# A change to a kernel

A Trainium2 kernel in Tile. Each change is traced through the code before it is run; then its result is given, and at the end why.

## The inputs

From the reference program:

~~~python
D_MODEL = 1024
BATCH = 1
SEQ = 1024
DEPTH = 1
CHUNK = 64
P_DIM = 256
SB_HEAD_DIM = 64
SB_WIDTH = 3 * D_MODEL // 8
SB_HEADS = SB_WIDTH // SB_HEAD_DIM
SB_QBLOCK = 128
ML_HEADS = 4
ML_WIDTH = 3 * D_MODEL // 8
ML_HEAD_DIM = ML_WIDTH // ML_HEADS
CONV_K = 4
SGU_WIDTH = D_MODEL - SB_WIDTH - ML_WIDTH
SGU_GROUPS = 4
SGU_GROUP_DIM = SGU_WIDTH // SGU_GROUPS
SGU_BLOCK = 128
IN_SPLITS = (SB_WIDTH, SB_WIDTH, SB_WIDTH, ML_WIDTH, ML_WIDTH, ML_WIDTH, ML_WIDTH, ML_HEADS, ML_HEADS, SGU_WIDTH, SGU_WIDTH)
N_IN = 3 * SB_WIDTH + 4 * ML_WIDTH + 2 * ML_HEADS + 2 * SGU_WIDTH
N_GROUPS = 4
EXPERTS_PER_GROUP = 8
N_EXPERTS = N_GROUPS * EXPERTS_PER_GROUP
TOP_K = 2
D_EXPERT = D_MODEL // 4
MOE_BLOCK = 512
EPS = 1e-6
kernel_name = "hymba_style_sb_mlstm_gmlp_hmoe_ple"
F32 = jnp.float32
~~~

The reference program's inputs, by name, type and shape:

~~~text
x: float32 [1, 1024, 1024]
p: float32 [1, 1, 1024, 256]
norm1_g: float32 [1, 1024]
w_in: float32 [1, 1024, 3208]
conv_w: float32 [1, 4, 768]
conv_b: float32 [1, 768]
igate_b: float32 [1, 4]
fgate_b: float32 [1, 4]
mnorm_g: float32 [1, 384]
sb_out_g: float32 [1, 384]
sgu_ln_g: float32 [1, 256]
sgu_ln_b: float32 [1, 256]
sgu_w: float32 [1, 4, 128, 128]
sgu_b: float32 [1, 4, 128]
sgu_out_g: float32 [1, 256]
w_out: float32 [1, 1024, 1024]
norm2_g: float32 [1, 1024]
router_gw: float32 [1, 1024, 4]
router_gb: float32 [1, 4]
router_ew: float32 [1, 1024, 32]
router_eb: float32 [1, 32]
w_gate: float32 [1, 32, 1024, 256]
w_up: float32 [1, 32, 1024, 256]
w_down: float32 [1, 32, 256, 1024]
ple_norm_g: float32 [1, 1024]
ple_gate_w: float32 [1, 1024, 1024]
ple_proj_w: float32 [1, 256, 1024]
final_g: float32 [1024]
~~~

## The kernel

This version passes the check below. Parts that the changes do not touch are left out, as marked.

~~~python
import math
from contextlib import ExitStack
import concourse.bass as bass
import concourse.tile as tile
from concourse import mybir
from concourse.bass import ds
from concourse.masks import make_identity
from concourse._compat import with_exitstack
F32 = mybir.dt.float32
F16 = mybir.dt.float16
I32 = mybir.dt.int32
AF = mybir.ActivationFunctionType
OP = mybir.AluOpType
AX = mybir.AxisListType
PSUM = bass.MemoryType.PSUM
DRAM = bass.MemoryType.DRAM
P = 128
S = 1024
D = 1024
NT = S // P
KT = D // P
EPS = 1e-6
SW = 64.0
ISW = 1.0 / SW
HA = 6
DA = 64
WA = HA * DA
HM = 4
DM = 96
WM = HM * DM
WU = 256
NG = 4
CQA, CKA, CVA = 0, 384, 768
CQB, CKB, CVB, COB = 1152, 1536, 1920, 2304
CUC = 2696
NE = 32
EPG = 8
DE = 256
CAP = 128
BIG = 1 << 20
# ... lines 41 to 46 stand in the diff
                  router_gw, router_gb, router_ew, router_eb, w_gate, w_up, w_down,
                  ple_norm_g, ple_gate_w, ple_proj_w, final_g, out, dbg=None, stop=99):
    nc = tc.nc
    dbg = dbg or {}
    def pool(c, name, bufs=1, side="left", space=None):
        kw = {"space": space} if space is not None else {"side": side, "reuse_waits": "tile"}
        return c.enter_context(tc.tile_pool(name=name, bufs=bufs, **kw))
    const = pool(ctx, "const")
    dram = pool(ctx, "dram", space=DRAM)
    ps = pool(ctx, "ps", 1, space=PSUM)
    small = pool(ctx, "small", 4)
    jk = const.tile([P, D], F16, name="jk")
    turn = {}
    def bank(which, name, dt=F32, n=512):
        i = turn.get(which, 0)
        turn[which] = i + 1
        b = which[i % len(which)]
        return ps.tile([P, n], dt, tag="b" + b, name=name)
    def tap(name, view, src):
        if name in dbg:
            nc.sync.dma_start(view(dbg[name]), src)
    def rows(src, n):
        return bass.AP(tensor=src.tensor, offset=src.offset, ap=[[0, P], [1, n]])
    def rsq(ms, n, cnt, name, tag):
        a = small.tile([P, n], F32, name=name + "a", tag=tag + "a")
        nc.vector.tensor_scalar(a, ms, 1.0 / cnt, EPS, op0=OP.mult, op1=OP.add)
# ... lines 73 to 75 left out
    def rnorm(src, n, name, tag):
        ms = small.tile([P, 1], F32, name=name, tag=tag + "m")
        nc.scalar.activation(jk[:, :n], src, AF.Square, accum_out=ms)
        return rsq(ms, 1, n, name, tag)
    def split(hi, lo, src, scale):
        nc.scalar.activation(hi, src, AF.Copy, scale=scale)
        nc.vector.scalar_tensor_tensor(lo, src, scale, hi, op0=OP.mult, op1=OP.subtract)
    def mm3(o, a, w, first, last):
        nc.tensor.matmul(o, a[0], w[0], start=first, stop=False)
        nc.tensor.matmul(o, a[0], w[1], start=False, stop=False)
        nc.tensor.matmul(o, a[1], w[0], start=False, stop=last)
# ... lines 87 to 89 left out
    ident = const.tile([P, P], F32, name="ident")
    make_identity(nc, ident)
    identh = const.tile([P, P], F16, name="identh")
    nc.vector.tensor_copy(identh, ident)
    negm = const.tile([P, P], F16, name="negm")
    nc.vector.memset(negm, 0.0)
    nc.gpsimd.affine_select(negm, negm, pattern=[[-1, P]], compare_op=OP.is_gt, fill=-60000.0,
# ... lines 97 to 101 left out
    tri = const.tile([P, P], F16, name="tri")
# ... lines 103 to 105 left out
    ones = const.tile([P, P], F16, name="ones")
    nc.vector.memset(ones, 1.0)
    one1 = const.tile([P, 1], F32, name="one1")
    nc.vector.memset(one1, 1.0)
    gy = const.tile([P, D], F32, name="gy")
    COLS = const.tile([P, NT, P], F32, name="COLS")
    gates = const.tile([P, NT, 8], F32, name="gates")
    vec = const.tile([P, 64], F32, name="vec")
    zqk = dram.tile([2 * WM, S], F32, name="zqk")
    zvb = dram.tile([S, HM * (DM + 1)], F32, name="zvb")
    zob = dram.tile([S, WM], F32, name="zob")
    zyc = dram.tile([S, WU], F32, name="zyc")
    mxd = dram.tile([HM, S], F32, name="mxd")
    dcd = dram.tile([HM, NT], F32, name="dcd")
    hn2s = dram.tile([S, 2 * D], F16, name="hn2s")
    h2s = dram.tile([S, D], F32, name="h2s")
    pps = dram.tile([S, D], F32, name="pps")
    tab = dram.tile([S * NE, 4], I32, name="tab")
    ys = dram.tile([2 * S, D], F32, name="ys")
    cL = ExitStack()
    hp = pool(cL, "hT")
    hTh = hp.tile([P, KT, S], F16, name="hTh")
# ... lines 128 to 137 stand in the diff
            for c0, cn in cols:
# ... lines 139 to 146 stand in the diff
        for k in range(KT):
            a = [w[:, k, c0:c0 + m] for w in W]
            mm3(pz[:m], a, (hTh[:, k, sl], hTl[:, k, sl]), k == 0, k == KT - 1)
        return pz
    def projN(name, W, c0, n, t):
        pz = bank("012", name)
        sl = slice(t * P, t * P + P)
        for k in range(KT):
            mm3(pz[:, :n], (hTh[:, k, sl], hTl[:, k, sl]), [w[:, k, c0:c0 + n] for w in W], k == 0, k == KT - 1)
        return pz
    with ExitStack() as cx:
        xp = pool(cx, "xp", 3, "right")
        g1 = xp.tile([P, D], F32, name="g1", bufs=1)
        vrow = xp.tile([64, P], F32, name="vrow", bufs=1)
        nc.vector.memset(vrow, 0.0)
        for t in range(NT):
            xt = xp.tile([P, D], F32, name=f"x{t}", tag="x")
            nc.sync.dma_start(xt, x[0, t * P:(t + 1) * P, :])
            if t == 0:
                nc.scalar.dma_start(g1, rows(norm1_g, D))
                WV = load_w("wv", [(CVA, WA)])
            if t == 3:
                W0 = load_w("w0", [(CQA, P), (CKA, P)])
            r = rnorm(xt, D, f"r1_{t}", "n1")
            nc.vector.scalar_tensor_tensor(xt, xt, r, g1, op0=OP.mult, op1=OP.mult)
            for k0 in (0, 4):
                pt = bank("56", f"pt{t}{k0}")
                for k in range(4):
                    nc.tensor.transpose(pt[:, k * P:(k + 1) * P], xt[:, (k0 + k) * P:(k0 + k + 1) * P], ident)
                sl = slice(t * P, t * P + P)
                split(hTh[:, k0:k0 + 4, sl], hTl[:, k0:k0 + 4, sl], pt.rearrange("p (k t) -> p k t", t=P), 1.0)
        nc.scalar.dma_start(vrow[8:16], ple_norm_g[0].rearrange("(k c) -> k c", c=P))
        nc.scalar.dma_start(vrow[16:40], conv_w[0].rearrange("j (k c) -> (j k) c", c=P))
        nc.scalar.dma_start(vrow[40:46], conv_b[0].rearrange("(k c) -> k c", c=P))
        nc.scalar.dma_start(vrow[46:50], sgu_b[0])
        for src, o, n in ((sb_out_g, 0, WA), (mnorm_g, WA, WM), (sgu_out_g, WA + WM, WU)):
            nc.gpsimd.dma_start(gy[:, o:o + n], rows(src, n))
        pv = bank("56", "pvec")
        nc.tensor.transpose(pv[:, :64], vrow, ident[:64, :64])
        nc.vector.tensor_copy(vec, pv[:, :64])
    cR = ExitStack()
# ... lines 188 to 268 stand in the diff
    nc.gpsimd.dma_start(lb, rows(sgu_ln_b, WU))
    sw = up.tile([P, NG, P], F32, name="sw")
    nc.sync.dma_start(sw, sgu_w[0].rearrange("g t s -> t g s"))
    nc.vector.memset(sw[0:64, :, 64:128], 0.0)
    swT = up.tile([P, NG, P], F32, name="swT")
    pt = bank("012", "psw")
    for g in range(NG):
        nc.tensor.transpose(pt[:, g * P:(g + 1) * P], sw[:, g, :], ident)
    nc.vector.tensor_copy(swT, pt.rearrange("p (g t) -> p g t", t=P))
    def sgu(i, u, vt):
        st = u2.tile([P, NG, 6], F32, name=f"st{i}", tag="st")
        mv = u2.tile([P, NG, 2], F32, name=f"mv{i}", tag="mv")
        for g in range(NG):
            nc.vector.bn_stats(st[:, g], vt[:, g])
            nc.vector.bn_aggr(mv[:, g], st[:, g])
        r = rsq(mv[:, :, 1], NG, 1.0, f"rs{i}", "sv")
        vn = u2.tile([P, NG, 64], F32, name=f"vn{i}", tag="vn")
        for g in range(NG):
            nc.vector.tensor_scalar(vn[:, g], vt[:, g], mv[:, g, 0:1], r[:, g:g + 1], op0=OP.subtract, op1=OP.mult)
        vf = vn.rearrange("p g d -> p (g d)")
        nc.gpsimd.tensor_tensor(vf, vf, lg, op=OP.mult)
        nc.gpsimd.tensor_tensor(vf, vf, lb, op=OP.add)
        pm = bank("012", f"pm{i}")
        for g in range(NG):
            nc.tensor.matmul(pm[:, g * 64:(g + 1) * 64], swT[:, g], vn[:, g], start=True, stop=True)
        yc = u2.tile([P, WU], F32, name=f"yc{i}", tag="yc")
        for g in range(NG):
            gs = slice(g * 64, g * 64 + 64)
            nc.vector.scalar_tensor_tensor(yc[:, gs], pm[:, gs], vec[:, 46 + g:47 + g], u[:, gs],
                                           op0=OP.add, op1=OP.mult)
        r = rnorm(yc, WU, f"ru{i}", "su")
        nc.vector.scalar_tensor_tensor(yc, yc, r, gy[:, WA + WM:], op0=OP.mult, op1=OP.mult)
        nc.sync.dma_start(zyc[i * P:(i + 1) * P, :], yc)
        tap("y", lambda d: d[i * P:(i + 1) * P, WA + WM:], yc)
    WU2 = [load_w(f"wuv{a}", [(CUC + a * WU, WU)]) for a in range(2)]
    for i0 in (0, 4):
        uv = up.tile([P, 4, 2, WU], F32, name=f"uv{i0}", tag="uv")
        for i in range(4):
            pz = bank("012", f"puv{i0 + i}")
            sl = slice((i0 + i) * P, (i0 + i + 1) * P)
            for a in range(2):
                for k in range(KT):
                    mm3(pz[:, a * WU:(a + 1) * WU], (hTh[:, k, sl], hTl[:, k, sl]), [w[:, k, :WU] for w in WU2[a]],
                        k == 0, k == KT - 1)
            nc.scalar.activation(uv[:, i].rearrange("p a n -> p (a n)"), pz, AF.Copy, scale=ISW)
        nc.scalar.activation(uv, uv, AF.Gelu_apprx_tanh)
# ... lines 315 to 354 stand in the diff
            for tp in (2, 1, 0):
                nc.vector.scalar_tensor_tensor(ca, cx_[:, tp:tp + S], cw(tp), ca, op0=OP.mult, op1=OP.add)
            sg = cx_[:, 0:S]
            nc.vector.tensor_scalar(sg, ca, -1.0, ZCLAMP, op0=OP.mult, op1=OP.min)
            nc.scalar.activation(sg, sg, AF.Exp)
            nc.scalar.activation(sg, sg, AF.Ln, bias=one1)
# ... lines 361 to 367 stand in the diff
    wol = op_.tile([P, KT, D], F16, name="wol")
    for k0 in range(0, KT, 2):
        st = op_.tile([P, 2, D], F32, name=f"wos{k0}", tag="wos")
        nc.sync.dma_start(st, w_out[0, k0 * P:(k0 + 2) * P, :].rearrange("(k q) n -> q k n", q=P))
        split(woh[:, k0:k0 + 2], wol[:, k0:k0 + 2], st, SW)
    g2 = op_.tile([P, D], F32, name="g2")
    nc.gpsimd.dma_start(g2, rows(norm2_g, D))
    wrs = op_.tile([P, KT, 36], F32, name="wrs")
    nc.sync.dma_start(wrs[:, :, 0:4], router_gw[0].rearrange("(k q) n -> q k n", q=P))
    nc.sync.dma_start(wrs[:, :, 4:36], router_ew[0].rearrange("(k q) n -> q k n", q=P))
    wr = op_.tile([P, KT, 2, 36], F16, name="wr")
    split(wr[:, :, 0], wr[:, :, 1], wrs, SW)
# ... lines 380 to 382 left out
    fill = op_.tile([P, NE * S // P // 4, 4], I32, name="fill")
# ... lines 384 to 386 left out
        nc.gpsimd.dma_start(tab.rearrange("(a q r) c -> a q r c", q=P, a=4)[a], fill)
    wi = op_.tile([P, 4], F32, name="wi")
    nc.gpsimd.iota(wi, pattern=[[-1, 4]], base=4, channel_multiplier=0, allow_small_or_imprecise_dtypes=True)
    ei = op_.tile([P, NE], F32, name="ei")
    nc.gpsimd.iota(ei, pattern=[[1, NE]], base=0, channel_multiplier=0, allow_small_or_imprecise_dtypes=True)
    vals = op_.tile([P, NT, 2, 4], I32, name="vals")
    for k in range(2):
        nc.gpsimd.iota(vals[:, :, k, 0], pattern=[[P, NT]], base=0, channel_multiplier=1)
        nc.gpsimd.iota(vals[:, :, k, 1], pattern=[[P, NT]], base=k * S, channel_multiplier=1)
    nc.gpsimd.memset(vals[:, :, :, 3:4], 0)
    vf32 = vals.bitcast(F32)
# ... lines 398 to 451 stand in the diff
        sm = lambda n, name, dt=F32: small.tile([P, n], dt, name=f"{name}{t}", tag=name)
        gm = sm(1, "gm")
        nc.vector.tensor_reduce(gm, gl, axis=AX.X, op=OP.max)
        gx = sm(4, "gx")
        nc.vector.tensor_scalar(gx, gl, gm, None, op0=OP.subtract)
        gs = sm(1, "gs")
        nc.scalar.activation(gx, gx, AF.Exp, accum_out=gs)
        eq = sm(4, "eq")
        nc.vector.scalar_tensor_tensor(eq, gl, gm, wi, op0=OP.is_equal, op1=OP.mult)
        top = sm(1, "top")
        nc.vector.tensor_reduce(top, eq, axis=AX.X, op=OP.max)
        nc.vector.tensor_scalar(eq, eq, top, -1e30, op0=OP.is_lt, op1=OP.mult)
        em = sm(NE, "em")
        nc.vector.tensor_tensor(em.rearrange("p (g e) -> p g e", e=EPG), el.rearrange("p (g e) -> p g e", e=EPG),
                                eq.unsqueeze(2).to_broadcast([P, 4, EPG]), op=OP.add)
# ... lines 467 to 475 left out
        Mh = sm(NE, "Mh", F16)
        nc.vector.tensor_tensor(Mh, M[0], M[1], op=OP.add)
        pp_ = bank("2", f"ppos{t}")[:, :NE]
        nc.tensor.matmul(pp_, tri, Mh, start=True, stop=False)
        nc.tensor.matmul(pp_, ones, Macc, start=False, stop=True)
        nc.vector.tensor_tensor(Macc, Macc, Mh, op=OP.add)
        dx = sm(1, "dx")
        nc.vector.tensor_tensor(dx, mx[:, 1:2], mx[:, 0:1], op=OP.subtract)
        nc.scalar.activation(dx, dx, AF.Exp)
        dn = sm(1, "den")
        nc.vector.scalar_tensor_tensor(dn, dx, 1.0, gs, op0=OP.add, op1=OP.mult)
        nc.vector.reciprocal(dn, dn)
        nc.vector.tensor_scalar(vf32[:, t, 0, 2:3], dn, ISW, None, op0=OP.mult)
        nc.vector.scalar_tensor_tensor(vf32[:, t, 1, 2:3], dx, ISW, dn, op0=OP.mult, op1=OP.mult)
        slot = sm(NE, "slot")
        nc.vector.scalar_tensor_tensor(slot, pp_, float(NE), ei, op0=OP.mult, op1=OP.add)
# ... lines 492 to 496 left out
        for k in range(2):
            s_ = nc.gpsimd.indirect_dma_start(
                out=tab, out_offset=bass.IndirectOffsetOnAxis(ap=si[:, k:k + 1], axis=0),
# ... lines 500 to 502 left out
            sc.append(s_)
    cM = ExitStack()
    mp = pool(cM, "mp", 1, "right")
    m2 = pool(cM, "m2", 2, "right")
    o2 = pool(cM, "o2", 2, "right")
    DC = mp.tile([DM, HM, NT], F32, name="DC")
    nc.sync.dma_start(DC, bass.AP(tensor=dcd.tensor, offset=dcd.offset, ap=[[0, DM], [1, HM * NT]]).rearrange("p (h s) -> p h s", s=NT))
    Cst = mp.tile([DM, HM, DM + 1], F32, name="Cst")
    bc = lambda a, n: a.unsqueeze(2).to_broadcast([P, HM, n])
    def mlstm(c):
        sl = slice(c * P, c * P + P)
        qk = m2.tile([DM, 2 * HM, P], F32, name=f"qk{c}", tag="qk")
        nc.sync.dma_start(qk, zqk.rearrange("(a c) s -> c a s", c=DM)[:, :, sl])
        va = m2.tile([P, HM, DM + 1], F32, name=f"va{c}", tag="va")
        nc.sync.dma_start(va.rearrange("p h d -> p (h d)"), zvb[sl, :])
        sg = m2.tile([P, WM], F32, name=f"sg{c}", tag="sg")
        nc.sync.dma_start(sg, zob[sl, :])
        WT = m2.tile([P, HM, P], F32, name=f"WT{c}", tag="WT")
        nc.sync.dma_start(WT, bass.AP(tensor=mxd.tensor, offset=mxd.offset + c * P, ap=[[0, P], [S, HM], [1, P]]))
        for h in range(HM):
            nc.vector.scalar_tensor_tensor(WT[:, h], WT[:, h], COLS[:, c, h:h + 1], wmask, op0=OP.add, op1=OP.min)
        nc.scalar.activation(WT, WT, AF.Exp)
        pS = bank("3", f"pS{c}")
# ... lines 526 to 529 left out
        pn = bank("4", f"pn{c}")
        for h in range(HM):
            nc.tensor.matmul(pn[:, h * 97:(h + 1) * 97], Pm[:, h], va[:, h], start=True, stop=True)
        nd = m2.tile([P, HM, DM + 1], F32, name=f"nd{c}", tag="nd")
        v97 = lambda a: a[:, :HM * 97].rearrange("p (h d) -> p h d", d=97)
        if c:
            pi = bank("5", f"pi{c}")
            for h in range(HM):
                nc.tensor.matmul(pi[:, h * 97:(h + 1) * 97], qk[:, h], Cst[:, h], start=True, stop=True)
            nc.vector.tensor_tensor(nd, v97(pi), bc(COLS[:, c, 64:68], DM + 1), op=OP.mult)
            nc.vector.tensor_tensor(nd, nd, v97(pn), op=OP.add)
        else:
            nc.vector.tensor_copy(nd, v97(pn))
        if c < NT - 1:
            pk = bank("7", f"pkt{c}")
            for h in range(HM):
                nc.tensor.transpose(pk[:, h * DM:(h + 1) * DM], qk[:, HM + h], ident[:DM, :DM])
            kt = m2.tile([P, HM * DM], F32, name=f"kt{c}", tag="kt")
            nc.scalar.activation(kt, pk[:, :HM * DM], AF.Copy)
            vw = m2.tile([P, HM, DM + 1], F32, name=f"vw{c}", tag="vw")
            nc.gpsimd.tensor_tensor(vw, va, bc(COLS[:, c, 32:36], DM + 1), op=OP.mult)
            pc = bank("6", f"pcs{c}")
            for h in range(HM):
                nc.tensor.matmul(pc[:DM, h * 97:(h + 1) * 97], kt[:, h * DM:(h + 1) * DM], vw[:, h], start=True, stop=True)
            if c == 0:
                nc.vector.tensor_copy(Cst, v97(pc[:DM]))
            else:
                for h in range(HM):
                    nc.vector.scalar_tensor_tensor(Cst[:, h], Cst[:, h], DC[:, h, c:c + 1], pc[:DM, h * 97:(h + 1) * 97],
                                                   op0=OP.mult, op1=OP.add)
        dn = small.tile([P, HM], F32, name=f"dn{c}", tag="dn")
        nc.vector.scalar_tensor_tensor(dn, nd[:, :, DM], -1.0, COLS[:, c, 96:100], op0=OP.mult, op1=OP.max)
        nc.vector.tensor_tensor(dn, dn, nd[:, :, DM], op=OP.max)
        rd = small.tile([P, HM], F32, name=f"rd{c}", tag="rd")
        nc.vector.reciprocal(rd, dn)
        hh = m2.tile([P, HM, DM], F32, name=f"hh{c}", tag="hh")
        nc.vector.tensor_tensor(hh, nd[:, :, 0:DM], bc(rd, DM), op=OP.mult)
        tap("hb_raw", lambda d: d[c * P:(c + 1) * P, :].rearrange("q (h d) -> q h d", d=DM), hh)
        ms = small.tile([P, HM], F32, name=f"msm{c}", tag="ms4")
        jk = m2.tile([P, HM, DM], F32, name=f"jkm{c}", tag="jkm")
        nc.gpsimd.tensor_tensor(jk, hh, hh, op=OP.mult)
        nc.vector.tensor_reduce(ms, jk, axis=AX.X, op=OP.add)
        r = rsq(ms, HM, DM, f"rm{c}", "nm")
        nc.vector.tensor_tensor(hh, hh, bc(r, DM), op=OP.mult)
# ... lines 574 to 577 left out
    def out_proj(t, yb):
        sl = slice(t * P, t * P + P)
        yc = o2.tile([P, WU], F32, name=f"ycl{t}", tag="ycl")
        nc.sync.dma_start(yc, zyc[sl, :])
        tap("y", lambda d: d[sl, WA:WA + WM], yb)
        yT = o2.tile([P, 2, KT, P], F16, name=f"yT{t}", tag="yT")
        for a, y in enumerate((ya[:, t], yb)):
            pt = bank("7", f"yt{t}{a}")
            for b in range(3):
                nc.tensor.transpose(pt[:, b * P:(b + 1) * P], y[:, b * P:(b + 1) * P], ident)
            nc.tensor.transpose(pt[:, 3 * P:], yc[:, a * P:(a + 1) * P], ident)
            split(yT[:, 0, 4 * a:4 * a + 4], yT[:, 1, 4 * a:4 * a + 4], pt.rearrange("p (k t) -> p k t", t=P), 1.0)
        xt = o2.tile([P, D], F32, name=f"xr{t}", tag="xr")
        nc.sync.dma_start(xt, x[0, sl, :])
        h2 = o2.tile([P, D], F32, name=f"h2{t}", tag="h2")
        for nh in range(2):
            ns = slice(nh * 512, nh * 512 + 512)
            po = bank("01", f"po{t}{nh}")
            for j, k in enumerate(KMAP):
                mm3(po, (yT[:, 0, j], yT[:, 1, j]), (woh[:, k, ns], wol[:, k, ns]), j == 0, j == KT - 1)
            nc.vector.scalar_tensor_tensor(h2[:, ns], po, ISW, xt[:, ns], op0=OP.mult, op1=OP.add)
        nc.sync.dma_start(h2s[sl, :], h2)
        tap("h2", lambda d: d[sl, :], h2)
        r = rnorm(h2, D, f"ro{t}", "no")
        nc.vector.scalar_tensor_tensor(xt, h2, r, g2, op0=OP.mult, op1=OP.mult)
        hl = o2.tile([P, 2, D], F16, name=f"hl{t}", tag="hl")
        nc.scalar.activation(hl[:, 0], xt, AF.Copy)
        nc.gpsimd.tensor_tensor(hl[:, 1], xt, hl[:, 0], op=OP.subtract)
        nc.sync.dma_start(hn2s[sl, :], hl.rearrange("p a n -> p (a n)"))
        hT = o2.tile([P, 2, KT, P], F16, name=f"h2T{t}", tag="h2T")
        for a in range(2):
            pt = bank("2", f"h2t{t}{a}", F16, 1024)
            for k in range(KT):
                nc.tensor.transpose(pt[:, k * P:(k + 1) * P], hl[:, a, k * P:(k + 1) * P], identh)
            (nc.vector.tensor_copy if a else nc.scalar.copy)(hT[:, a], pt.rearrange("p (k t) -> p k t", t=P))
        pr = bank("2", f"pr{t}")[:, :72].rearrange("p (a n) -> p a n", a=2)
# ... lines 614 to 618 left out
        nc.vector.tensor_reduce(ls, pr.rearrange("p a n -> p n a"), axis=AX.X, op=OP.add)
        lt = small.tile([P, 36], F32, name=f"lt{t}", tag="lt")
        nc.vector.scalar_tensor_tensor(lt, ls, ISW, rb, op0=OP.mult, op1=OP.add)
        tap("lg", lambda d: d[sl, :], lt)
        route(t, lt)
    for c in range(NT):
# ... lines 625 to 628 left out
    pcn = bank("2", "pcn")[:, :NE]
# ... lines 630 to 632 left out
    nc.vector.tensor_reduce(mxc, cnt, axis=AX.X, op=OP.max)
# ... lines 634 to 637 left out
    cM.close()
    cO.close()
    cR.close()
    ysc = []
    def expert(e, wg, wu, wd, tb, xg, wst, wx):
        tbf = tb.bitcast(F32)
        gw = [wx.tile([P, KT, 2 * DE], F16, name=f"g{a}{e}", tag=f"g{a}") for a in "hl"]
        dw = [wx.tile([P, 2, D], F16, name=f"d{a}{e}", tag=f"d{a}") for a in "hl"]
        for a, w in enumerate((wg, wu)):
            st = wst.tile([P, KT, DE], F32, name=f"gst{e}{a}", tag="wst")
            nc.sync.dma_start(st, w.rearrange("(k q) n -> q k n", q=P))
            split(gw[0][:, :, a * DE:(a + 1) * DE], gw[1][:, :, a * DE:(a + 1) * DE], st, SW)
        st = wst.tile([P, 2, D], F32, name=f"dst{e}", tag="wst")
        nc.sync.dma_start(st, wd.rearrange("(k q) n -> q k n", q=P))
        split(dw[0], dw[1], st, SW)
        nc.gpsimd.indirect_dma_start(
            out=xg.rearrange("p a k n -> p (a k n)"), out_offset=None, in_=hn2s,
            in_offset=bass.IndirectOffsetOnAxis(ap=tb[:, 0:1], axis=0),
            bounds_check=S - 1, oob_is_err=False)
        xT = wx.tile([P, 2, KT, P], F16, name=f"xT{e}", tag="xT")
        for a in range(2):
            pt = bank("01", f"xt{e}{a}", F16, 1024)
            for k in range(KT):
                nc.tensor.transpose(pt[:, k * P:(k + 1) * P], xg[:, a, k], identh)
            (nc.vector.tensor_copy if a else nc.scalar.copy)(xT[:, a], pt.rearrange("p (k t) -> p k t", t=P))
        pg = bank("23", f"pg{e}")
# ... lines 664 to 666 left out
        nc.scalar.activation(sg_, pg[:, :DE], AF.Silu, scale=ISW)
        hm = wx.tile([P, DE], F32, name=f"hm{e}", tag="hm")
        nc.vector.scalar_tensor_tensor(hm, pg[:, DE:], ISW, sg_, op0=OP.mult, op1=OP.mult)
        ph = bank("4", f"ph{e}")
        for k in range(2):
            nc.tensor.transpose(ph[:, k * P:(k + 1) * P], hm[:, k * P:(k + 1) * P], ident)
        hT = wx.tile([P, 2, 2, P], F16, name=f"hT{e}", tag="hT")
        split(hT[:, 0], hT[:, 1], ph[:, :2 * P].rearrange("p (k t) -> p k t", t=P), 1.0)
        yo = wx.tile([P, D], F32, name=f"yo{e}", tag="yo")
        for nh in range(2):
            ns = slice(nh * 512, nh * 512 + 512)
            pd = bank("56", f"pd{e}{nh}")
            for k in range(2):
                mm3(pd, (hT[:, 0, k], hT[:, 1, k]), (dw[0][:, k, ns], dw[1][:, k, ns]), k == 0, k == 1)
            nc.scalar.activation(yo[:, ns], pd, AF.Copy, scale=tbf[:, 2:3])
        s_ = nc.gpsimd.indirect_dma_start(
            out=ys, out_offset=bass.IndirectOffsetOnAxis(ap=tb[:, 1:2], axis=0),
            in_=yo, in_offset=None, bounds_check=2 * S - 1, oob_is_err=False)
        for o in ysc if e != "o" else ():
            tc.declare_no_dep(s_.ins, o.ins, reason="distinct rows")
        ysc.append(s_)
    cP = ExitStack()
    c4 = ExitStack()
    wst = pool(c4, "wst", NWST)
    with ExitStack() as cp:
        pj = pool(cp, "pj", 2, "right")
        pw = [pj.tile([P, 2, D], F16, name=f"pj{a}", bufs=1) for a in "hl"]
        st = wst.tile([P, 2, D], F32, name="pjs", tag="wst")
        nc.sync.dma_start(st, ple_proj_w[0].rearrange("(k q) n -> q k n", q=P))
        split(pw[0], pw[1], st, SW)
        for t in range(NT):
            sl = slice(t * P, t * P + P)
# ... lines 699 to 728 left out
    for k0 in range(0, KT, 2):
        st = wst.tile([P, 2, D], F32, name=f"pgs{k0}", tag="wst")
# ... lines 731 to 752 left out
    for t in range(NT):
        sl = slice(t * P, t * P + P)
# ... lines 755 to 758 left out
        pq = g5.tile([P, D], F32, name=f"pq{t}", tag="pq")
# ... lines 760 to 767 left out
        for k0 in range(0, KT, 4):
            pt = bank("01", f"h3t{t}{k0}")
# ... lines 770 to 780 left out
        nc.gpsimd.tensor_tensor(gt, gt, pq, op=OP.mult)
# ... lines 782 to 792 left out
def kernel(**inputs):
# ... lines 794 to 800 left out
    for name in _INS:
        a = _np.ascontiguousarray(inputs[name])
        arrays[f"in_{name}_dram"] = a
        args.append(nc.dram_tensor(f"in_{name}_dram", a.shape, _mybir.dt.from_np(a.dtype), kind="ExternalInput").ap())
    for i, (shape, dtype) in enumerate(_OUTS):
        dt = _mybir.dt.from_np(_np.dtype(dtype))
        args.append(nc.dram_tensor(f"out_{i}_dram", shape, dt, kind="ExternalOutput").ap())
# ... lines 808 to 812 left out
~~~

## The check

Each version is built for the chip and then run in the instruction-level simulator with its race detector on. The run must end, and the outputs must be finite and agree with the reference within bounds. A version can fail by a data race, a semaphore race, a deadlock, NaN or inf, wrong values, a read of memory that it has not written, or a refusal by the build. The simulator fills memory that was never written with NaN and refuses most reads of bytes that still belong to an earlier tile. Tile gives a tile its slot at its first write; tiles of one tag take their slots in the order in which the code first writes them, while other ready work may be reordered; a deadlock over slots is found when the kernel is built.

## Change 1, to the kernel above

~~~diff
--- before.py
+++ after.py
@@ -41,6 +41,7 @@
 ZCLAMP = 40.0
 NB = WM + 8
 NWST = 6
+FOUR = {mybir.EngineType.PE, mybir.EngineType.Activation, mybir.EngineType.DVE, mybir.EngineType.Pool}
 @with_exitstack
 def hybrid_kernel(ctx, tc, x, p, norm1_g, w_in, conv_w, conv_b, igate_b, fgate_b, mnorm_g, sb_out_g,
                   sgu_ln_g, sgu_ln_b, sgu_w, sgu_b, sgu_out_g, w_out, norm2_g,
@@ -128,10 +129,11 @@
     hTl = hp.tile([P, KT, S], F16, name="hTl")
     wp = pool(cL, "wp", 2)
     ev = pool(cL, "ev", 2)
-    def load_w(name, cols):
+    def load_w(name, cols, defer=False):
         n = sum(c[1] for c in cols)
         wh = wp.tile([P, KT, NB], F16, name=name + "h", tag="wh")
         wl = wp.tile([P, KT, NB], F16, name=name + "l", tag="wl")
+        parts = []
         for k0 in range(0, KT, 4):
             st = wp.tile([P, 4, NB], F32, name=f"{name}s{k0}", tag="wst")
             o = 0
@@ -139,8 +141,10 @@
                 nc.sync.dma_start(st[:, :, o:o + cn],
                                   w_in[0, k0 * P:(k0 + 4) * P, c0:c0 + cn].rearrange("(k q) n -> q k n", q=P))
                 o += cn
-            split(wh[:, k0:k0 + 4, :n], wl[:, k0:k0 + 4, :n], st[:, :, :n], SW)
-        return wh, wl
+            parts.append((wh[:, k0:k0 + 4, :n], wl[:, k0:k0 + 4, :n], st[:, :, :n], SW))
+            if not defer:
+                split(*parts.pop())
+        return (wh, wl, parts) if defer else (wh, wl)
     def projT(name, W, c0, m, half):
         pz = bank("012", name)
         sl = slice(half * 512, half * 512 + 512)
@@ -188,81 +192,94 @@
     yap = pool(cR, "yap", 1, "right")
     ya = yap.tile([P, NT, WA], F32, name="ya")
     cA = ExitStack()
-    qkp = pool(cA, "qkp", 2, "right")
     vp = pool(cA, "vp", 1, "right")
     V = vp.tile([P, NT, HA, 2, DA], F16, name="V")
-    at = pool(cA, "at", 2, "right")
-    def proj_qk(j, W):
-        QH = qkp.tile([P, 2, S], F16, name=f"QH{j}", tag="QH")
-        QL = qkp.tile([P, 2, S], F16, name=f"QL{j}", tag="QL")
-        KS = qkp.tile([P, 2, S], F16, name=f"KS{j}", tag="KS")
+    def late(pend, fn):
+        for f in pend:
+            f()
+        pend[:] = [fn] if fn else []
+    def proj_qk(j, W, QK, pend):
+        QH, QL, KS = QK
         A, B = slice(0, 64), slice(64, 128)
-        for half in range(2):
-            sl = slice(half * 512, half * 512 + 512)
-            pq = projT(f"pq{j}{half}", W, 0, P, half)
+        def q_out(pq, sl):
             for q, R in ((0, A), (1, B)):
                 split(QH[R, q, sl], QL[R, q, sl], pq[R], ISW)
-            pk = projT(f"pk{j}{half}", W, P, P, half)
+            for T in (QH, QL):
+                nc.sync.dma_start(T[B, 0, sl], T[A, 0, sl])
+                nc.sync.dma_start(T[A, 1, sl], T[B, 1, sl])
+        def k_out(pk, sl):
             for q, R, O in ((0, A, B), (1, B, A)):
                 nc.scalar.activation(KS[R, q, sl], pk[R], AF.Copy, scale=ISW)
                 nc.vector.scalar_tensor_tensor(KS[O, q, sl], pk[R], ISW, KS[R, q, sl],
                                                op0=OP.mult, op1=OP.subtract)
-            for T in (QH, QL):
-                nc.sync.dma_start(T[B, 0, sl], T[A, 0, sl])
-                nc.sync.dma_start(T[A, 1, sl], T[B, 1, sl])
-        return QH, QL, KS
-    def attention(j, T):
-        QH, QL, KS = T
-        for q in range(2):
-            h = 2 * j + q
-            for i in range(NT):
-                n = (i + 1) * P
-                tsl = slice(i * P, i * P + P)
-                zc = at.tile([P, S], F32, name=f"zc{h}{i}", tag="zc")
-                sp = at.tile([P, S], F32, name=f"sp{h}{i}", tag="sp")
-                cc = at.tile([P, S], F32, name=f"cc{h}{i}", tag="cc")
-                for s0 in range(0, n, 512):
-                    m = min(512, n - s0)
-                    pz = bank("34", f"z{h}{i}{s0}")
-                    nc.tensor.matmul(pz[:, :m], QH[:, q, tsl], KS[:, q, s0:s0 + m], start=True, stop=False)
-                    last = s0 + m == n
-                    nc.tensor.matmul(pz[:, :m], QL[:, q, tsl], KS[:, q, s0:s0 + m], start=False, stop=not last)
-                    if last:
-                        nc.tensor.matmul(pz[:, m - P:m], identh, negm, start=False, stop=True)
-                    nc.vector.tensor_scalar(zc[:, s0:s0 + m], pz[:, :m], 0.125, ZCLAMP, op0=OP.mult, op1=OP.min)
-                nc.scalar.activation(sp[:, :n], zc[:, :n], AF.Exp)
-                nc.scalar.activation(sp[:, :n], sp[:, :n], AF.Ln, bias=one1)
-                nc.vector.tensor_tensor_scan(cc[:, :n][:, ::-1], one1.to_broadcast([P, n]), sp[:, :n][:, ::-1],
-                                             0.0, op0=OP.mult, op1=OP.add)
-                nc.gpsimd.tensor_tensor(zc[:, :n], zc[:, :n], cc[:, :n], op=OP.subtract)
-                nc.scalar.activation(cc[:, :n], zc[:, :n], AF.Exp)
-                pa = bank("7", f"av{h}{i}")[:, :P].rearrange("p (l d) -> p l d", l=2)
-                for s0 in range(0, i + 1, 4):
-                    m = min(4, i + 1 - s0)
-                    pt = bank("56", f"at{h}{i}{s0}")
-                    for b in range(m):
-                        nc.tensor.transpose(pt[:, b * P:(b + 1) * P], cc[:, (s0 + b) * P:(s0 + b + 1) * P], ident)
-                    ah = at.tile([P, 512], F16, name=f"ah{h}{i}{s0}", tag="ah")
-                    al = at.tile([P, 512], F16, name=f"al{h}{i}{s0}", tag="al")
-                    split(ah[:, :m * P], al[:, :m * P], pt[:, :m * P], 1.0)
-                    for b in range(m):
-                        sb = s0 + b
-                        nc.tensor.matmul(pa.rearrange("p l d -> p (l d)"), ah[:, b * P:(b + 1) * P],
-                                         V[:, sb, h].rearrange("p l d -> p (l d)"), start=(sb == 0), stop=False)
-                        nc.tensor.matmul(pa[:, 0, :], al[:, b * P:(b + 1) * P], V[:, sb, h, 0, :],
-                                         start=False, stop=(sb == i))
-                nc.vector.tensor_reduce(ya[:, i, h * DA:(h + 1) * DA], pa.rearrange("p l d -> p d l"),
-                                        axis=AX.X, op=OP.add)
+        for half in range(2):
+            sl = slice(half * 512, half * 512 + 512)
+            for i, f in ((0, q_out), (1, k_out)):
+                pz = projT(f"pq{j}{half}{i}", W, i * P, P, half)
+                late(pend, lambda f=f, pz=pz, sl=sl: f(pz, sl))
+                yield
+    def qk_tiles(j):
+        return [qkp.tile([P, 2, S], F16, name=f"{n}{j}", tag=n) for n in ("QH", "QL", "KS")]
+    class Step:
+        def __init__(self, QK, h, i):
+            self.QK, self.h, self.i, self.n = QK, h, i, (i + 1) * P
+        def scores(self):
+            QH, QL, KS = self.QK
+            h, i, n, q = self.h, self.i, self.n, self.h % 2
+            self.zc = at.tile([P, S], F32, name=f"zc{h}{i}", tag="zc", bufs=3)
+            self.sp = at.tile([P, S], F32, name=f"sp{h}{i}", tag="sp")
+            tsl = slice(i * P, i * P + P)
+            for s0 in range(0, n, 512):
+                m = min(512, n - s0)
+                pz = bank("34", f"z{h}{i}{s0}")
+                nc.tensor.matmul(pz[:, :m], QH[:, q, tsl], KS[:, q, s0:s0 + m], start=True, stop=False)
+                last = s0 + m == n
+                nc.tensor.matmul(pz[:, :m], QL[:, q, tsl], KS[:, q, s0:s0 + m], start=False, stop=not last)
+                if last:
+                    nc.tensor.matmul(pz[:, m - P:m], identh, negm, start=False, stop=True)
+                nc.vector.tensor_scalar(self.zc[:, s0:s0 + m], pz[:, :m], 0.125, ZCLAMP, op0=OP.mult, op1=OP.min)
+            nc.scalar.activation(self.sp[:, :n], self.zc[:, :n], AF.Exp)
+            nc.scalar.activation(self.sp[:, :n], self.sp[:, :n], AF.Ln, bias=one1)
+        def sums(self):
+            n, zc = self.n, self.zc
+            cc = at.tile([P, S], F32, name=f"cc{self.h}{self.i}", tag="cc")
+            nc.vector.tensor_tensor_scan(cc[:, :n][:, ::-1], one1.to_broadcast([P, n]), self.sp[:, :n][:, ::-1],
+                                         0.0, op0=OP.mult, op1=OP.add)
+            nc.gpsimd.tensor_tensor(zc[:, :n], zc[:, :n], cc[:, :n], op=OP.subtract)
+        def weights(self):
+            nc.scalar.activation(self.zc[:, :self.n], self.zc[:, :self.n], AF.Exp)
+        def turned(self):
+            h, i = self.h, self.i
+            self.a = []
+            for s0 in range(0, i + 1, 4):
+                m = min(4, i + 1 - s0)
+                pt = bank("56", f"at{h}{i}{s0}")
+                for b in range(m):
+                    nc.tensor.transpose(pt[:, b * P:(b + 1) * P], self.zc[:, (s0 + b) * P:(s0 + b + 1) * P], ident)
+                ah = at.tile([P, 512], F16, name=f"ah{h}{i}{s0}", tag="ah", bufs=4)
+                al = at.tile([P, 512], F16, name=f"al{h}{i}{s0}", tag="al", bufs=4)
+                split(ah[:, :m * P], al[:, :m * P], pt[:, :m * P], 1.0)
+                self.a += [(ah[:, b * P:(b + 1) * P], al[:, b * P:(b + 1) * P]) for b in range(m)]
+        def values(self):
+            h, i = self.h, self.i
+            pa = bank("7", f"av{h}{i}")[:, :P].rearrange("p (l d) -> p l d", l=2)
+            for sb, (ah, al) in enumerate(self.a):
+                nc.tensor.matmul(pa.rearrange("p l d -> p (l d)"), ah, V[:, sb, h].rearrange("p l d -> p (l d)"),
+                                 start=(sb == 0), stop=False)
+                nc.tensor.matmul(pa[:, 0, :], al, V[:, sb, h, 0, :], start=False, stop=(sb == i))
+            nc.vector.tensor_reduce(ya[:, i, h * DA:(h + 1) * DA], pa.rearrange("p l d -> p d l"),
+                                    axis=AX.X, op=OP.add)
+            if h == HA - 1:
+                r = rnorm(ya[:, i], WA, f"ra{i}", "na")
+                nc.vector.scalar_tensor_tensor(ya[:, i], ya[:, i], r, gy[:, 0:WA], op0=OP.mult, op1=OP.mult)
+                tap("y", lambda d: d[i * P:(i + 1) * P, 0:WA], ya[:, i])
     for t in range(NT):
         pz = projN(f"pv{t}", WV, 0, WA, t)
         src = pz[:, :WA].rearrange("p (h d) -> p h d", d=DA)
         split(V[:, t, :, 0, :], V[:, t, :, 1, :], src, ISW)
-    attention(0, proj_qk(0, W0))
-    for j in (1, 2):
-        W = load_w(f"w{j}", [(CQA + j * P, P), (CKA + j * P, P)])
-        attention(j, proj_qk(j, W))
-    up = pool(cA, "up", 1, "right")
-    u2 = pool(cA, "u2", 2, "right")
+    cU = ExitStack()
+    up = pool(cU, "up", 1, "right")
+    u2 = pool(cU, "u2", 2, "right")
     lg = up.tile([P, WU], F32, name="lng")
     nc.gpsimd.dma_start(lg, rows(sgu_ln_g, WU))
     lb = up.tile([P, WU], F32, name="lnb")
@@ -315,40 +332,36 @@
         tc.keep_in_program_order(nc.scalar.preload_act_table_set("natural_log_exp_and_others"))
         for i in range(4):
             sgu(i0 + i, uv[:, i, 0], uv[:, i, 1].rearrange("p (g d) -> p g d", g=NG))
-    cA.close()
-    for i in range(NT):
-        r = rnorm(ya[:, i], WA, f"ra{i}", "na")
-        nc.vector.scalar_tensor_tensor(ya[:, i], ya[:, i], r, gy[:, 0:WA], op0=OP.mult, op1=OP.mult)
-        tap("y", lambda d: d[i * P:(i + 1) * P, 0:WA], ya[:, i])
-    def proj_tok(nm, c0, n):
-        W = load_w("w" + nm, [(c0, n)])
+    cU.close()
+    qkp = pool(cA, "qkp", 2, "right")
+    at = pool(cA, "at", 2, "right")
+    gr = pool(cA, "gr", 1, "right")
+    def proj_ob(W, pend):
+        def ob_out(pz, t):
+            zr = ev.tile([P, HM * (DM + 1)], F32, name=f"zob{t}", tag="zr")[:, :WM]
+            nc.vector.tensor_scalar(gates[:, t, :], pz[:, WM:WM + 8], ISW, None, op0=OP.mult)
+            nc.vector.tensor_scalar(zr, pz[:, :WM], -ISW, ZCLAMP, op0=OP.mult, op1=OP.min)
+            nc.scalar.activation(zr, zr, AF.Exp)
+            nc.scalar.activation(zr, zr, AF.Ln, bias=one1)
+            nc.scalar.activation(zr, zr, AF.Exp, scale=-1.0)
+            nc.gpsimd.tensor_tensor(zr, zr, gy[:, WA:WA + WM], op=OP.mult)
+            nc.sync.dma_start(zob[t * P:(t + 1) * P, :], zr)
         for t in range(NT):
-            pz = projN(f"p{nm}{t}", W, 0, n, t)
-            zr = ev.tile([P, HM, DM + 1], F32, name=f"z{nm}{t}", tag="zr")
-            tsl = slice(t * P, t * P + P)
-            if nm == "vb":
-                nc.vector.memset(zr[:, :, DM:], 1.0)
-                nc.scalar.activation(zr[:, :, :DM], pz[:, :WM].rearrange("p (h d) -> p h d", h=HM), AF.Copy, scale=ISW)
-                nc.sync.dma_start(zvb[tsl, :], zr.rearrange("p h d -> p (h d)"))
-            else:
-                zf = zr.rearrange("p h d -> p (h d)")[:, :WM]
-                nc.vector.tensor_scalar(gates[:, t, :], pz[:, WM:WM + 8], ISW, None, op0=OP.mult)
-                nc.vector.tensor_scalar(zf, pz[:, :WM], -ISW, ZCLAMP, op0=OP.mult, op1=OP.min)
-                nc.scalar.activation(zf, zf, AF.Exp)
-                nc.scalar.activation(zf, zf, AF.Ln, bias=one1)
-                nc.scalar.activation(zf, zf, AF.Exp, scale=-1.0)
-                nc.gpsimd.tensor_tensor(zf, zf, gy[:, WA:WA + WM], op=OP.mult)
-                nc.sync.dma_start(zob[tsl, :], zf)
-    proj_tok("ob", COB, WM + 8)
-    for b, c0 in ((0, CQB), (1, CKB)):
-        W = load_w(f"wc{b}", [(c0, WM)])
-        for j in range(3):
-            jj = 3 * b + j
-            cx_ = ev.tile([P, S + 3], F32, name=f"cx{jj}", tag="cx", bufs=1)
-            nc.vector.memset(cx_[:, 0:3], 0.0)
-            for half in range(2):
-                pz = projT(f"pc{jj}{half}", W, j * P, P, half)
-                nc.scalar.activation(cx_[:, 3 + half * 512:3 + half * 512 + 512], pz, AF.Copy, scale=ISW)
+            pz = projN(f"pob{t}", W, 0, WM + 8, t)
+            late(pend, lambda pz=pz, t=t: ob_out(pz, t))
+            yield
+    def proj_vb(W, pend):
+        def vb_out(pz, t):
+            zr = ev.tile([P, HM, DM + 1], F32, name=f"zvb{t}", tag="zr")
+            nc.vector.memset(zr[:, :, DM:], 1.0)
+            nc.scalar.activation(zr[:, :, :DM], pz[:, :WM].rearrange("p (h d) -> p h d", h=HM), AF.Copy, scale=ISW)
+            nc.sync.dma_start(zvb[t * P:(t + 1) * P, :], zr.rearrange("p h d -> p (h d)"))
+        for t in range(NT):
+            pz = projN(f"pvb{t}", W, 0, WM, t)
+            late(pend, lambda pz=pz, t=t: vb_out(pz, t))
+            yield
+    def proj_conv(b, W, pend):
+        def conv(jj, cx_):
             ca = ev.tile([P, S], F32, name=f"ca{jj}", tag="ca")
             cw = lambda tp: vec[:, 16 + 6 * tp + jj:17 + 6 * tp + jj]
             nc.vector.tensor_scalar(ca, cx_[:, 3:], cw(3), vec[:, 40 + jj:41 + jj], op0=OP.mult, op1=OP.add)
@@ -361,7 +374,145 @@
             nc.scalar.activation(sg, sg, AF.Exp, scale=-1.0)
             nc.gpsimd.tensor_tensor(ca, ca, sg, op=OP.mult)
             nc.sync.dma_start(zqk[jj * P:(jj + 1) * P, :], ca)
-    proj_tok("vb", CVB, WM)
+        cxs = [None]
+        def cx_out(pz, half, jj):
+            if half == 0:
+                cxs[0] = ev.tile([P, S + 3], F32, name=f"cx{jj}", tag="cx", bufs=1)
+                nc.vector.memset(cxs[0][:, 0:3], 0.0)
+            cx_ = cxs[0]
+            nc.scalar.activation(cx_[:, 3 + half * 512:3 + half * 512 + 512], pz, AF.Copy, scale=ISW)
+            if half:
+                conv(jj, cx_)
+        for j in range(3):
+            jj = 3 * b + j
+            for half in range(2):
+                pz = projT(f"pc{jj}{half}", W, j * P, P, half)
+                late(pend, lambda pz=pz, half=half, jj=jj: cx_out(pz, half, jj))
+                yield
+    def gate_rows():
+        gb = gr.tile([HM, 2], F32, name="gb")
+        nc.sync.dma_start(gb[:, 0:1], igate_b.rearrange("o h -> h o"))
+        nc.sync.dma_start(gb[:, 1:2], fgate_b.rearrange("o h -> h o"))
+        ROWS = gr.tile([P, NT, P], F32, name="ROWS")
+        nc.gpsimd.memset(ROWS, 0.0)
+        g3 = ROWS[0:4]
+        li = g3.rearrange("p c l -> p (c l)")
+        lf = gr.tile([HM, S], F32, name="lf")
+        for q, dst in ((0, li), (1, lf)):
+            for half in range(2):
+                pt = bank("56", f"g{q}{half}")
+                for t4 in range(4):
+                    nc.tensor.transpose(pt[:HM, t4 * P:(t4 + 1) * P],
+                                        gates[:, half * 4 + t4, q * HM:(q + 1) * HM], ident)
+                nc.vector.tensor_scalar(dst[:, half * 512:half * 512 + 512], pt[:HM], gb[:, q:q + 1], None, op0=OP.add)
+                yield
+        ga = gr.tile([HM, S], F32, name="ga")
+        nc.scalar.activation(ga, lf, AF.Abs)
+        nc.scalar.activation(ga, ga, AF.Exp, scale=-1.0)
+        nc.scalar.activation(ga, ga, AF.Ln, bias=one1[:HM])
+        yield
+        nc.vector.scalar_tensor_tensor(lf, lf, 0.0, ga, op0=OP.min, op1=OP.subtract)
+        yield
+        mm = gr.tile([HM, 1 + S], F32, name="mmr")
+        nc.vector.memset(mm[:, 0:1], 0.0)
+        nc.vector.tensor_tensor_scan(mm[:, 1:], lf, li, 0.0, op0=OP.add, op1=OP.max)
+        yield
+        for c in range(NT):
+            sl = slice(c * P, c * P + P)
+            nc.vector.tensor_tensor_scan(ga[:, sl], one1[:HM].to_broadcast([HM, P]), lf[:, sl], 0.0, op0=OP.mult, op1=OP.add)
+        yield
+        r3 = lambda a: a.rearrange("p (c l) -> p c l", l=P)
+        nc.vector.tensor_tensor(g3, g3, r3(ga), op=OP.subtract)
+        yield
+        nmx = r3(lf)
+        nc.vector.tensor_tensor(nmx, r3(ga), r3(mm[:, 1:]), op=OP.subtract)
+        nc.sync.dma_start(mxd, nmx.rearrange("p c l -> p (c l)"))
+        yield
+        ti = r3(ga)
+        nc.vector.tensor_tensor(ti, g3, nmx[:, :, P - 1:P].to_broadcast([HM, NT, P]), op=OP.add)
+        yield
+        nc.scalar.activation(ROWS[32:36], ti, AF.Exp)
+        yield
+        nc.vector.tensor_tensor(ti, nmx, r3(mm[:, 0:S])[:, :, 0:1].to_broadcast([HM, NT, P]), op=OP.add)
+        yield
+        nc.scalar.activation(ti, ti, AF.Exp)
+        yield
+        nc.vector.tensor_copy(ROWS[64:68], ti)
+        nc.sync.dma_start(dcd, ti[:, :, P - 1])
+        yield
+        lsc = gr.tile([HM, 1], F32, name="lsc")
+        nc.vector.memset(lsc, 0.5 * math.log(DM))
+        nc.scalar.activation(ROWS[96:100], r3(mm[:, 1:]), AF.Exp, scale=-1.0, bias=lsc)
+        for c in range(NT):
+            pt = bank("56", f"rc{c}")
+            nc.tensor.transpose(pt[:, :P], ROWS[:, c, :], ident)
+            nc.vector.tensor_copy(COLS[:, c, :], pt[:, :P])
+            if c % 2:
+                yield
+    QKS = [qk_tiles(0)]
+    pend = []
+    for _ in proj_qk(0, W0, QKS[0], pend):
+        pass
+    late(pend, None)
+    def filler():
+        jobs = [("w1", [(CQA + P, P), (CKA + P, P)], lambda W: proj_qk(1, W, QKS[1], pend)),
+                ("wob", [(COB, WM + 8)], lambda W: proj_ob(W, pend)),
+                ("w2", [(CQA + 2 * P, P), (CKA + 2 * P, P)], lambda W: proj_qk(2, W, QKS[2], pend)),
+                ("wc0", [(CQB, WM)], lambda W: proj_conv(0, W, pend)),
+                ("wc1", [(CKB, WM)], lambda W: proj_conv(1, W, pend)),
+                ("wvb", [(CVB, WM)], lambda W: proj_vb(W, pend))]
+        W = load_w(jobs[0][0], jobs[0][1], True)
+        for p_ in W[2]:
+            split(*p_)
+        side = None
+        for n, (_, _, job) in enumerate(jobs):
+            if n in (0, 2):
+                QKS.append(qk_tiles(n // 2 + 1))
+            nxt = None
+            for g, _ in enumerate(job(W[:2])):
+                if g == 0 and n + 1 < len(jobs):
+                    nxt = load_w(jobs[n + 1][0], jobs[n + 1][1], True)
+                if g in (2, 3) and nxt:
+                    split(*nxt[2][g - 2])
+                if side:
+                    next(side, None)
+                yield
+            if n == 1:
+                late(pend, None)
+                side = gate_rows()
+            W = nxt
+        late(pend, None)
+        if side:
+            for _ in side:
+                pass
+        yield
+    with tc.manual_schedule(engines=FOUR):
+        fill_ = filler()
+        NG_ = 2 * 4 + 8 + 12 + 8
+        weight = [1.0 + 0.6 * i for i in range(NT)] * HA
+        done, acc, total = 0, 0.0, sum(weight)
+        steps = []
+        for s_i in range(HA * NT + 3):
+            if s_i >= 2 and s_i - 2 < HA * NT:
+                steps[s_i - 2].weights()
+            if s_i < HA * NT:
+                h = s_i // NT
+                steps.append(Step(QKS[h // 2], h, s_i % NT))
+                steps[s_i].scores()
+            if s_i >= 1 and s_i - 1 < HA * NT:
+                steps[s_i - 1].sums()
+            if s_i >= 2 and s_i - 2 < HA * NT:
+                steps[s_i - 2].turned()
+            if s_i >= 3:
+                steps[s_i - 3].values()
+            if s_i < HA * NT:
+                acc += weight[s_i]
+                while done < NG_ * acc / total:
+                    next(fill_, None)
+                    done += 1
+        for _ in fill_:
+            pass
+    cA.close()
     cO = ExitStack()
     op_ = pool(cO, "op", 1, "right")
     woh = op_.tile([P, KT, D], F16, name="woh")
@@ -398,54 +549,6 @@
     Macc = op_.tile([P, NE], F16, name="Macc")
     nc.vector.memset(Macc, 0.0)
     sc = []
-    with ExitStack() as cg:
-        gr = pool(cg, "gr", 1, "right")
-        gb = gr.tile([HM, 2], F32, name="gb")
-        nc.sync.dma_start(gb[:, 0:1], igate_b.rearrange("o h -> h o"))
-        nc.sync.dma_start(gb[:, 1:2], fgate_b.rearrange("o h -> h o"))
-        li = gr.tile([HM, S], F32, name="li")
-        lf = gr.tile([HM, S], F32, name="lf")
-        for q, dst in ((0, li), (1, lf)):
-            for half in range(2):
-                pt = bank("56", f"g{q}{half}")
-                for t4 in range(4):
-                    nc.tensor.transpose(pt[:HM, t4 * P:(t4 + 1) * P],
-                                        gates[:, half * 4 + t4, q * HM:(q + 1) * HM], ident)
-                nc.vector.tensor_scalar(dst[:, half * 512:half * 512 + 512], pt[:HM], gb[:, q:q + 1], None, op0=OP.add)
-        ga = gr.tile([HM, S], F32, name="ga")
-        nc.scalar.activation(ga, lf, AF.Abs)
-        nc.scalar.activation(ga, ga, AF.Exp, scale=-1.0)
-        nc.scalar.activation(ga, ga, AF.Ln, bias=one1[:HM])
-        nc.vector.scalar_tensor_tensor(lf, lf, 0.0, ga, op0=OP.min, op1=OP.subtract)
-        mm = gr.tile([HM, 1 + S], F32, name="mmr")
-        nc.vector.memset(mm[:, 0:1], 0.0)
-        nc.vector.tensor_tensor_scan(mm[:, 1:], lf, li, 0.0, op0=OP.add, op1=OP.max)
-        rm = gr.tile([HM, NT, P], F32, name="rm")
-        nc.vector.memset(rm, 1.0)
-        nc.vector.memset(rm[:, :, 0:1], 0.0)
-        nc.vector.tensor_tensor_scan(ga, rm.rearrange("p c l -> p (c l)"), lf, 0.0, op0=OP.mult, op1=OP.add)
-        ROWS = gr.tile([P, NT, P], F32, name="ROWS")
-        nc.gpsimd.memset(ROWS, 0.0)
-        g3 = ROWS[0:4]
-        r3 = lambda a: a.rearrange("p (c l) -> p c l", l=P)
-        nc.vector.tensor_tensor(g3, r3(li), r3(ga), op=OP.subtract)
-        nmx = r3(lf)
-        nc.vector.tensor_tensor(nmx, r3(ga), r3(mm[:, 1:]), op=OP.subtract)
-        nc.sync.dma_start(mxd, nmx.rearrange("p c l -> p (c l)"))
-        nc.vector.tensor_tensor(rm, g3, nmx[:, :, P - 1:P].to_broadcast([HM, NT, P]), op=OP.add)
-        nc.scalar.activation(ROWS[32:36], rm, AF.Exp)
-        ti = r3(li)
-        nc.vector.tensor_tensor(ti, nmx, r3(mm[:, 0:S])[:, :, 0:1].to_broadcast([HM, NT, P]), op=OP.add)
-        nc.scalar.activation(ti, ti, AF.Exp)
-        nc.vector.tensor_copy(ROWS[64:68], ti)
-        nc.sync.dma_start(dcd, ti[:, :, P - 1])
-        lsc = gr.tile([HM, 1], F32, name="lsc")
-        nc.vector.memset(lsc, 0.5 * math.log(DM))
-        nc.scalar.activation(ROWS[96:100], r3(mm[:, 1:]), AF.Exp, scale=-1.0, bias=lsc)
-        for c in range(NT):
-            pt = bank("56", f"rc{c}")
-            nc.tensor.transpose(pt[:, :P], ROWS[:, c, :], ident)
-            nc.vector.tensor_copy(COLS[:, c, :], pt[:, :P])
     cL.close()
     def route(t, lt):
         gl, el = lt[:, 0:4], lt[:, 4:36]
~~~

### Trace

**1. Hunks in order.**
- `FOUR`: a set of four engines.
- `load_w`: adds `defer`; with it the `split` calls that write tags `wh`/`wl` come later, while the DMAs into tag `wst` are issued at once. `wp` has 2 slots per tag.
- Attention: `proj_qk` becomes a generator with a late queue. `attention` becomes `Step`, with tags `zc` (3), `sp`/`cc` (2), `ah`/`al` (4) and banks 3-4, 5-6, 7.
- `attention(0, proj_qk(0, W0))` and the loads of `w1`, `w2` leave their place before the SGU part. The SGU part now follows the V projection, with its pools in `cU`.
- `proj_tok` and the conv loop become `proj_ob`, `proj_vb`, `proj_conv`, on banks 0-2.
- The gate block becomes `gate_rows`, in pool `gr`, on banks 5-6. `rm` goes, replaced by per-chunk scans. `li` becomes `ROWS[0:4]`.
- `filler` and the `manual_schedule` loop interleave everything. The old gate block goes.

**2. Conv and projection evacuations.** `late` emits the previous evacuation after the next projection's matmuls. `lambda pz=pz, half=half, jj=jj` binds at creation, so loop variables do not leak. At most two projection banks of three are open. `cxs[0]` is set at half 0 and read at half 1 of the same `jj`, in queue order. This closes.

**3. Does `QKS[2]` overwrite `QKS[0]` too early?** `qkp` has two slots. One head weighs 8 + 0.6·28 = 24.8, the total is 148.8 and `NG_` is 36. After step 15 `acc` is 49.6, so `done` is 12: four units of `w1`, eight of `wob`. Of the `w2` job itself, unit 13 emits only the matmuls; `q_out` first appears with unit 14, after step 16's scores. Heads 0 and 1 have all their reads emitted by then. `QKS[1]` is flushed at unit 5, before step 16. `QKS[2]` is flushed at unit 17, before step 32, where `done` reaches 24. This closes.

**4. Deferred weights in the filler.** For `w1`, `nxt` is loaded at g = 0 and split at g = 2 and 3. The slot it takes belonged to the job before the current one, whose last matmul was emitted before g = 0. The two `wst` slots were freed by the previous job's splits. This closes.

**5. `Step` lifetimes.** In iteration s the order is weights(s-2), scores(s), sums(s-1), turned(s-2), values(s-3). `zc` of s-3 had its last read in turned(s-3), one iteration earlier, so three slots suffice. `sp` of s-2 was read by sums(s-2) in iteration s-1, so two suffice. `turned` takes at most two `ah` per step, and values(s-3) comes after turned(s-2): two steps times two is four, equal to `bufs=4`. This closes.

**6. `gate_rows`.** `memset(ROWS, 0.0)` covers all 128 rows before the writes at 0, 32, 64 and 96. `g3 = ROWS[0:4]` holds `li`; the max scan reads it before `g3 - ga` replaces it. Eight scans starting at 0.0 with multiplier 1 equal the old reset mask. `ti = r3(ga)` is written only after `nmx` and `g3` have read `ga`. `gates` is complete: `late(pend, None)` runs at n = 1 before `side = gate_rows()`. This closes.

**7. Space in the attention phase, bytes per partition.** Visible const tiles about 12832, hT 32768, `wp` 4·6272 + 2·6272 = 37632, `ev` 3104 + 4108 + 8192 = 15404, `ya` 12288, `V` 12288, `qkp` 24576, `at` 28672 + 8192 = 36864, `gr` about 16452. The sum is 201104 against about 212992. That leaves 11888 for `small` and the omitted const tiles. `small` holds four slots of mostly 4 to 144 bytes per tag, some lines of it omitted. No overflow is shown.

**8. The moved SGU block and the weight slots.** Loads in code order: `WV = load_w("wv", ...)` at t = 0, `W0 = load_w("w0", ...)` at t = 3, then `WU2 = [load_w(f"wuv{a}", ...) for a in range(2)]`. These are not deferred, so each writes `wh` and `wl` in its splits. Tag `wh` has two slots:
- wv takes one slot, w0 the other.
- wuv0 takes wv's slot once the eight `projN(f"pv{t}", WV, ...)` have read it.
- wuv1 needs w0 or wuv0 to be released.

Before the change, `proj_qk(0, W0)`, `w1` and `w2` all preceded this point, so w0 was free. Now the only reader of W0 is `for _ in proj_qk(0, W0, QKS[0], pend)`, after `cU.close()`.

**9. Can wuv0 be released first?** Its readers are the `mm3` calls of `puv0` to `puv7`. Each `puv` tile holds both halves in one bank: a = 0 reads wuv0, a = 1 reads wuv1. `nc.scalar.activation(uv[:, i]..., pz, ...)` reads the whole bank, so no `puv` bank frees before wuv1 exists. With three banks in `"012"`, `puv0` to `puv2` fill them and `puv3` waits for `puv0`. The release of wuv0 needs `puv7`, so it needs wuv1. That route is closed.

**10. Can w0 be released first by reordering?** The `pq0..` matmuls need W0 and hT, which are ready early, and they lie outside `manual_schedule`, so the scheduler might hoist them. Their output is `projT`'s `bank("012", name)`, the same three tags as `puv` and `pm`. Tiles of one tag are first written in code order, so every `pq0..` tile comes behind all the `puv` and `pm` tiles of its bank. Even bank by bank, a `pq` tile waits for a `puv` tile that cannot be evacuated. In addition, the `pq` evacuations write `QH`, `QL` and `KS`.

**11. The cycle.** First write of wuv1's `wh` → release of w0 → the `pq0..` matmuls → banks 0-2 in turn → evacuation of `puv0` → its a = 1 matmuls → wuv1. Every edge is in printed lines, and no schedule breaks it.

**12. Weighing.** Steps 2 to 6 closed. Step 7 is tight, with small omitted parts, and is only a possible refusal. The cycle of step 11 is certain on every schedule and involves slots, so it should surface as a deadlock while the kernel is built. The forecast is a deadlock over the two `wh`/`wl` slots.

Verdict before the run: it deadlocks (chance of passing: 4 in 100).

### Result

The version deadlocked.

~~~text
DeadlockException: Deadlock detected!
Tile puv3_759 (needed by I-760, InstMatmult from kernel.py::85) is waiting for a slot of tag 'b0' of pool 'ps' (bufs=1); all of that tag's slots are held by puv0_609.
Tile w1s0_1477 (needed by I-1478, InstDMACopy from kernel.py::141) is waiting for a slot of tag 'wst' of pool 'wp' (bufs=2); all of that tag's slots are held by wuv1s0_600, wuv1s4_604.
Tile wuv1h_598 (needed by I-602, InstActivation from kernel.py::82) is waiting for a slot of tag 'wh' of pool 'wp' (bufs=2); all of that tag's slots are held by w0h_208, wuv0h_588.
If the tiles on a line above must be live at the same time, raise bufs= for their tag or give some of them another tag.
  line 911, in kernel: with _tile.TileContext(nc) as tc:
~~~

## Trying a fix

Step 8, with steps 9 to 11, already names it: wuv1h_598 waits on `wh`, held by w0h_208 and wuv0h_588, and puv3_759 waits for puv0_609. W0 must be loaded after the SGU readers; a third weight slot would enlarge the tight space of step 7.

~~~diff
--- before.py
+++ after.py
@@ -170,6 +170,4 @@
                 nc.scalar.dma_start(g1, rows(norm1_g, D))
                 WV = load_w("wv", [(CVA, WA)])
-            if t == 3:
-                W0 = load_w("w0", [(CQA, P), (CKA, P)])
             r = rnorm(xt, D, f"r1_{t}", "n1")
             nc.vector.scalar_tensor_tensor(xt, xt, r, g1, op0=OP.mult, op1=OP.mult)
@@ -334,4 +332,5 @@
             sgu(i0 + i, uv[:, i, 0], uv[:, i, 1].rearrange("p (g d) -> p g d", g=NG))
     cU.close()
+    W0 = load_w("w0", [(CQA, P), (CKA, P)])
     qkp = pool(cA, "qkp", 2, "right")
     at = pool(cA, "at", 2, "right")
~~~

The weight order becomes wv, wuv0, wuv1, w0, w1. The two SGU weights can be live together once the V projections release wv; w0 then waits only for earlier readers. No tile grows. The main risk is the attention phase, 201104 bytes by step 7 plus `small` and omitted tiles; a slot or race fault in the manual schedule is a smaller risk. Chance of passing: 77 in 100.

The patched version passed the check.

The run confirms that loading `w0` behind the SGU weights ends the deadlock and that the attention phase fits; the patched version was not run on a chip. The patch cures the fault. The try's sentence that `W0` must be loaded after the SGU readers is stricter than the fault requires: it is enough that `w0` comes behind `wuv0` and `wuv1` in the order of first writes, or that the readers of `w0` come ahead of the SGU part, as in the earlier kernel. The patch gives up the early load of `w0` under the normalisation loop and keeps the interleaving. The 201104 bytes taken from step 7 are not a count of the printed tiles, which add to 200512 unpadded; the risk named was not affected.

## Why change 1 failed

By the check's description a tile takes its slot at its first write, and tiles of one tag are first written in code order. A slot frees only after the last access to its tile. In the earlier passing kernel `attention(0, proj_qk(0, W0))` stood before the `WU2` loads, so `w0` was read and released before the second SGU weight needed a slot.

On a chip. The build stops while the instructions are being ordered, so no program exists and nothing reaches a chip.

The trace in hindsight. Steps 8 to 11 decided it, and the message confirms the links on tags `wh` and `b0`. The link from `w0` through the `pq` tiles is not in the message; it follows from the code. The trace did not mention that the load of `w1` also stalls, on the staging tag `wst`, a consequence of the same cycle.

Step 7, "Visible const tiles about 12832": the const tiles whose definitions are printed add to 12292 bytes before padding. Step 7, "`gr` about 16452": its tiles add to 16400. The sum becomes 200512, leaving about 12,300 of about 212,800 bytes.

Step 7 also rested on omitted const and `small` lines. The refusal it left open is settled: the patched version keeps these pools and tags and builds. The interleaving of steps 2 to 6 stands there unchanged too, and passed.

To carry over. When a block of work is moved past other loads of the same pool tag, list that tag's first writes in code order with each tile's last reader, and check that, wherever the slots are full, the holder that the next tile needs can be released by work that does not itself wait for that next tile, through PSUM bank order as well.
